# A change to a kernel

A Trainium2 kernel in Tile for eight cores. Each change is traced through the code before it is run; then its result is given, and at the end why.

## The reference

~~~python
import jax, jax.numpy as jnp
from jax import lax
import numpy as np
D_MODEL = 2048
BATCH = 1
SEQ = 1024
DEPTH = 1
D_MIX = D_MODEL
D_GMLP = D_MIX // 2
D_LRU = D_MIX - D_GMLP
CHUNK = 128
GMLP_HEAD_DIM = 128
N_GMLP_HEADS = D_GMLP // GMLP_HEAD_DIM
LRU_BLOCK = 128
N_LRU_BLOCKS = D_LRU // LRU_BLOCK
CONV_WIDTH = 4
LRU_C = 8.0
D_PLE = 256
EPS = 1e-6
D_IN_PROJ = 3 * D_GMLP + 2 * D_LRU
kernel_name = "hymba_gmlp_rglru_sandwich_ple"
def rmsnorm(x, g):
    xf = x.astype(jnp.float32)
    y = xf * lax.rsqrt(jnp.mean(xf * xf, axis=-1, keepdims=True) + EPS)
    return (y * g.astype(jnp.float32)).astype(x.dtype)
def layernorm(x, g, b):
    xf = x.astype(jnp.float32)
    mu = jnp.mean(xf, axis=-1, keepdims=True)
    xc = xf - mu
    y = xc * lax.rsqrt(jnp.mean(xc * xc, axis=-1, keepdims=True) + EPS)
    return (y * g.astype(jnp.float32) + b.astype(jnp.float32)).astype(x.dtype)
def gmlp_branch(u, v, ln_g, ln_b, w_s, b_s):
    bsz, s, _ = v.shape
    u = jax.nn.gelu(u)
    v = layernorm(jax.nn.gelu(v), ln_g, ln_b)
    vc = v.reshape(bsz, s // CHUNK, CHUNK, N_GMLP_HEADS, GMLP_HEAD_DIM)
    causal = jnp.tril(jnp.ones((CHUNK, CHUNK), dtype=bool))
    w = jnp.where(causal[None], w_s, jnp.zeros_like(w_s))
    mixed = jnp.einsum('hts,bcshd->bcthd', w, vc) + jnp.transpose(b_s)[None, None, :, :, None]
    return u * mixed.reshape(bsz, s, D_GMLP)
def _lin_rec_combine(left, right):
    a_l, b_l = left
    a_r, b_r = right
    return a_l * a_r, a_r * b_l + b_r
def rglru_branch(xb, conv_w, conv_b, w_a, b_a, w_x, b_x, lam):
    bsz, s, c = xb.shape
    xc = lax.conv_general_dilated(
        xb, conv_w, window_strides=(1,), padding=[(CONV_WIDTH - 1, 0)],
        dimension_numbers=('NWC', 'WIO', 'NWC'), feature_group_count=c) + conv_b
    xh = xc.reshape(bsz, s, N_LRU_BLOCKS, LRU_BLOCK)
    r = jax.nn.sigmoid(jnp.einsum('bshi,hij->bshj', xh, w_a) + b_a).reshape(bsz, s, c)
    i = jax.nn.sigmoid(jnp.einsum('bshi,hij->bshj', xh, w_x) + b_x).reshape(bsz, s, c)
    log_a = -LRU_C * r.astype(jnp.float32) * jax.nn.softplus(-lam.astype(jnp.float32))
    a = jnp.exp(log_a)
    mult = jnp.sqrt(-jnp.expm1(2.0 * log_a))
    is_first = (jnp.arange(s) == 0)[None, :, None]
    mult = jnp.where(is_first, jnp.ones_like(mult), mult)
    bt = mult * (i * xc).astype(jnp.float32)
    _, h = lax.associative_scan(_lin_rec_combine, (a, bt), axis=1)
    return h.astype(xb.dtype)
def setup_float32(seed: int = 0) -> dict:
    key = jax.random.key(0)
    ks = jax.random.split(key, 24)
    f32 = jnp.float32
    n = lambda k, shape, scale: jax.random.normal(k, shape, f32) * scale
    gain = lambda k, shape: 1.0 + 0.01 * jax.random.normal(k, shape, f32)
    x = jax.random.normal(ks[0], (BATCH, SEQ, D_MODEL), f32)
    p = jax.random.normal(ks[1], (DEPTH, BATCH, SEQ, D_PLE), f32)
    pre_g = gain(ks[2], (DEPTH, D_MODEL))
    w_in = n(ks[3], (DEPTH, D_MODEL, D_IN_PROJ), D_MODEL ** -0.5)
    gmlp_ln_g = gain(ks[4], (DEPTH, D_GMLP))
    gmlp_ln_b = n(ks[5], (DEPTH, D_GMLP), 0.01)
    gmlp_ws = n(ks[6], (DEPTH, N_GMLP_HEADS, CHUNK, CHUNK), CHUNK ** -0.5)
    gmlp_bs = gain(ks[7], (DEPTH, N_GMLP_HEADS, CHUNK))
    conv_w = n(ks[8], (DEPTH, CONV_WIDTH, 1, D_LRU), CONV_WIDTH ** -0.5)
    conv_b = n(ks[9], (DEPTH, D_LRU), 0.01)
    w_a = n(ks[10], (DEPTH, N_LRU_BLOCKS, LRU_BLOCK, LRU_BLOCK), LRU_BLOCK ** -0.5)
    b_a = n(ks[11], (DEPTH, N_LRU_BLOCKS, LRU_BLOCK), 0.01)
    w_x = n(ks[12], (DEPTH, N_LRU_BLOCKS, LRU_BLOCK, LRU_BLOCK), LRU_BLOCK ** -0.5)
    b_x = n(ks[13], (DEPTH, N_LRU_BLOCKS, LRU_BLOCK), 0.01)
    a0 = jax.random.uniform(ks[14], (DEPTH, D_LRU), f32, 0.9, 0.999)
    s0 = a0 ** (1.0 / LRU_C)
    lam = jnp.log(s0) - jnp.log1p(-s0)
    gmlp_out_g = gain(ks[15], (DEPTH, D_GMLP))
    lru_out_g = gain(ks[16], (DEPTH, D_LRU))
    w_out = n(ks[17], (DEPTH, D_MIX, D_MODEL), D_MIX ** -0.5)
    post_g = gain(ks[18], (DEPTH, D_MODEL))
    w_pe = n(ks[19], (DEPTH, D_PLE, D_MODEL), D_PLE ** -0.5)
    w_pg = n(ks[20], (DEPTH, D_MODEL, D_MODEL), D_MODEL ** -0.5)
    return {"x": x, "p": p, "pre_g": pre_g, "w_in": w_in, "gmlp_ln_g": gmlp_ln_g,
            "gmlp_ln_b": gmlp_ln_b, "gmlp_ws": gmlp_ws, "gmlp_bs": gmlp_bs,
            "conv_w": conv_w, "conv_b": conv_b, "w_a": w_a, "b_a": b_a, "w_x": w_x,
            "b_x": b_x, "lam": lam, "gmlp_out_g": gmlp_out_g, "lru_out_g": lru_out_g,
            "w_out": w_out, "post_g": post_g, "w_pe": w_pe, "w_pg": w_pg}
def reference_float32(x, p, pre_g, w_in, gmlp_ln_g, gmlp_ln_b, gmlp_ws, gmlp_bs, conv_w, conv_b,
              w_a, b_a, w_x, b_x, lam, gmlp_out_g, lru_out_g, w_out, post_g, w_pe, w_pg):
    h = x
    splits = [D_GMLP, 2 * D_GMLP, 3 * D_GMLP, 3 * D_GMLP + D_LRU]
    for l in range(DEPTH):
        hn = rmsnorm(h, pre_g[l])
        z = hn @ w_in[l]
        u, v, gate_a, xb, gate_b = jnp.split(z, splits, axis=-1)
        ya = gmlp_branch(u, v, gmlp_ln_g[l], gmlp_ln_b[l], gmlp_ws[l], gmlp_bs[l]) * jax.nn.silu(gate_a)
        yb = rglru_branch(xb, conv_w[l], conv_b[l], w_a[l], b_a[l], w_x[l], b_x[l], lam[l]) * jax.nn.silu(gate_b)
        y = jnp.concatenate([rmsnorm(ya, gmlp_out_g[l]), rmsnorm(yb, lru_out_g[l])], axis=-1)
        h = h + rmsnorm(y @ w_out[l], post_g[l])
        h = h + (p[l] @ w_pe[l]) * jax.nn.sigmoid(h @ w_pg[l])
    return h
_first_inputs = setup_float32
def setup_float32(seed=0):
    import zlib
    import numpy as np
    out = dict(_first_inputs(seed))
    spreads = {}
    factors = {'pre_g': 53.273,
     'gmlp_ln_g': 200.0,
     'gmlp_ln_b': 200.0,
     'gmlp_bs': 200.0,
     'b_a': 64.0,
     'b_x': 54.028,
     'gmlp_out_g': 200.0,
     'lru_out_g': 200.0,
     'post_g': 200.0,
     'conv_b': 29.205,
     'p': 3.674,
     'w_pe': 3.685,
     'w_pg': 5.263}
    for name, (base, spread) in spreads.items():
        noise = np.random.default_rng([zlib.crc32(name.encode()), seed]).standard_normal(out[name].shape)
        drawn = base * np.exp(spread * noise) if base else spread * noise
        out[name] = __import__('jax').numpy.asarray(drawn.astype(out[name].dtype))
    for name, factor in factors.items():
        out[name] = (out[name] * factor).astype(out[name].dtype)
    return out
_narrow_inputs = setup_float32
def setup_float32(seed=0):
    out = dict(_narrow_inputs(seed))
    wider = {'gmlp_ln_g': 12.0,
     'gmlp_ln_b': 12.0,
     'gmlp_bs': 10.88,
     'b_a': 3.78,
     'b_x': 3.71,
     'gmlp_out_g': 8.8,
     'lru_out_g': 8.5,
     'post_g': 6.13}
    for name, times in wider.items():
        mean = out[name].mean()
        out[name] = (mean + times * (out[name] - mean)).astype(out[name].dtype)
    return out
_drawn_inputs = setup_float32
def setup_float32(seed=0):
    import zlib
    import numpy as np
    out = dict(_drawn_inputs(seed))
    spreads = {}
    factors = {}
    for name, (base, spread) in spreads.items():
        noise = np.random.default_rng([zlib.crc32(name.encode()), seed]).standard_normal(out[name].shape)
        drawn = base * np.exp(spread * noise) if base else spread * noise
        out[name] = __import__('jax').numpy.asarray(drawn.astype(out[name].dtype))
    for name, factor in factors.items():
        out[name] = (out[name] * factor).astype(out[name].dtype)
    return out
def setup_inputs():
    return {k: jnp.asarray(v).astype(jnp.bfloat16) for k, v in setup_float32(0).items()}
def reference(**inputs):
    out = reference_float32(**{k: v.astype(jnp.float32) for k, v in inputs.items()})
    return jax.tree.map(lambda v: v.astype(jnp.bfloat16), out)
~~~

## The kernel

This version passes the check below.

~~~python
from contextlib import ExitStack
from concourse import bass, mybir
from concourse.libnrt import (
    PhysicalAddress,
    get_dma_mask_from_physical,
    logical_to_physical_core_id,
)
BF = mybir.dt.bfloat16
F32 = mybir.dt.float32
I32 = mybir.dt.int32
ACT = mybir.ActivationFunctionType
OP = mybir.AluOpType
AX = mybir.AxisListType
POOL = mybir.EngineType.Pool
GROUPS = [list(range(8))]
EPS = 1e-6
NODE = 128
ALL8 = ("core_a", "core_b", "hbm")
PAIR = ("core_a", "core_b")
def input_shard_spec():
    return {
        "p": (None, None, PAIR, None),
        "gmlp_ln_g": (None, ALL8),
        "gmlp_ln_b": (None, ALL8),
        "gmlp_ws": (None, ALL8, None, None),
        "gmlp_bs": (None, ALL8, None),
        "conv_w": (None, None, None, ALL8),
        "conv_b": (None, ALL8),
        "w_a": (None, ALL8, None, None),
        "b_a": (None, ALL8, None),
        "w_x": (None, ALL8, None, None),
        "b_x": (None, ALL8, None),
        "lam": (None, ALL8),
        "w_out": (None, None, "hbm"),
        "post_g": (None, "hbm"),
        "w_pe": (None, None, "hbm"),
        "w_pg": (None, None, "hbm"),
    }
def _peer(arm, rank):
    lg = arm.logical % NODE
    phys = logical_to_physical_core_id(lg - lg % 8 + rank, arm.node_id_4, trn_type="TRN2")
    pa = PhysicalAddress.from_phys(phys)
    mask = get_dma_mask_from_physical(arm.pa.phys, phys)
    return dict(pid=pa.pnc, routing_id=pa.rid, dma_engine_mask=mask)
def kernel(tc, ins, outs):
    nc = tc.nc
    V, S, G, T, Y = nc.vector, nc.scalar, nc.gpsimd, nc.tensor, nc.sync
    with ExitStack() as es:
        es.enter_context(tc.manual_schedule())
        _body(es, tc, ins, outs[0], nc, V, S, G, T, Y)
def _body(es, tc, ins, out, nc, V, S, G, T, Y):
    const = es.enter_context(tc.sbuf_pool(name="const", bufs=1))
    psum = es.enter_context(tc.psum_pool(name="psum", bufs=1))
    def P(bank, name, shape=(128, 512), dt=F32):
        return psum.tile(list(shape), dt, tag=f"b{bank}", name=name)
    H = [slice(0, 512), slice(512, 1024)]
    s1 = ExitStack()
    p1 = s1.enter_context(tc.sbuf_pool(name="p1", bufs=1))
    wk = s1.enter_context(tc.sbuf_pool(name="wk", bufs=2))
    rows_g = const.tile([16, 128], BF, name="rows_g")
    xR = [p1.tile([128, 1024], BF, name=f"xR{k}", tag="xR", bufs=6) for k in range(16)]
    xT = [p1.tile([128, 1024], BF, name=f"xT{k}") for k in range(16)]
    for k in range(16):
        Y.dma_start_transpose(out=xR[k][:], in_=ins["x"][0, :, k * 128 : (k + 1) * 128])
    pT = const.tile([128, 2, 256], BF, name="pT")
    wsT = const.tile([128, 128], BF, name="wsT")
    Y.dma_start_transpose(out=pT[:], in_=ins["p"][0, 0])
    Y.dma_start_transpose(out=wsT[:], in_=ins["gmlp_ws"][0, 0])
    SEG1 = (3, 1, 4)
    SEG2 = (2, 0)
    wi1 = [p1.tile([128, 4, 3, 128], BF, name=f"wi1_{q}") for q in range(4)]
    wi2 = [p1.tile([128, 16, 128], BF, name=f"wi2_{q}") for q in range(2)]
    wv = ins["w_in"][0].rearrange("(k p) (g h c) -> p k g h c", p=128, g=5, h=8)
    def win_src(pid, k0, k1, g):
        return wv[:, k0:k1, g, bass.ds(pid, 1), :].rearrange("p k h c -> p k (h c)")
    pid_s = S.partition_id()
    for j in (0, 2):
        S.dma_start(out=wi1[0][:, :, j, :], in_=win_src(pid_s, 0, 4, SEG1[j]))
    G.dma_start(out=rows_g[:], in_=ins["pre_g"][0].rearrange("(k c) -> k c", c=128))
    pid_g = G.partition_id()
    G.dma_start(out=wi1[0][:, :, 1, :], in_=win_src(pid_g, 0, 4, SEG1[1]))
    ident = const.tile([128, 128], BF, name="ident")
    G.memset(ident[:], 0.0)
    G.affine_select(
        out=ident[:], in_=ident[:], pattern=[[-1, 128]], compare_op=OP.not_equal,
        fill=1.0, base=0, channel_multiplier=1,
    )
    rows = const.tile([32, 128], BF, name="rows")
    wa = const.tile([128, 128], BF, name="wa")
    wx = const.tile([128, 128], BF, name="wx")
    bs_row = const.tile([1, 128], BF, name="bs_row")
    lnb = const.tile([128, 128], BF, name="lnb")
    smalls = [
        (rows[16:20, :], ins["conv_w"][0, :, 0, :]),
        (rows[20:21, :], ins["conv_b"][:, :]),
        (rows[21:22, :], ins["b_a"][0]),
        (rows[22:23, :], ins["b_x"][0]),
        (rows[23:24, :], ins["lam"][:, :]),
        (rows[24:25, :], ins["gmlp_ln_g"][:, :]),
        (rows[0:8, :], ins["gmlp_out_g"][0].rearrange("(k c) -> k c", c=128)),
        (rows[8:16, :], ins["lru_out_g"][0].rearrange("(k c) -> k c", c=128)),
        (wa[:], ins["w_a"][0, 0]),
        (wx[:], ins["w_x"][0, 0]),
        (bs_row[:], ins["gmlp_bs"][0]),
        (lnb[:], ins["gmlp_ln_b"][:, :].to_broadcast([128, 128])),
    ]
    touch = const.tile([1, 4], BF, name="touch")
    for q in range(1, 4):
        G.tensor_copy(touch[:, q : q + 1], xR[(0, 0, 3, 7)[q]][0:1, 0:1])
        for j, g in enumerate(SEG1):
            G.dma_start(out=wi1[q][:, :, j, :], in_=win_src(pid_g, 4 * q, 4 * q + 4, g))
        for dst, src in smalls[6 * (q - 1) : 6 * q]:
            G.dma_start(out=dst, in_=src)
    pid_y = Y.partition_id()
    hb_y = Y.snap(pid_y % 2)
    pr_y = Y.snap(pid_y // 2)
    oth_y = Y.snap(1 - hb_y)
    for q, g in enumerate(SEG2):
        for k0 in (0, 8):
            Y.dma_start(out=wi2[q][:, k0 : k0 + 8, :], in_=win_src(pid_y, k0, k0 + 8, g))
    wo = [const.tile([128, 4, 1024], BF, name=f"wo{q}") for q in range(4)]
    wpe = const.tile([128, 2, 1024], BF, name="wpe")
    xn = const.tile([128, 2, 1024], BF, name="xn")
    pg_b = const.tile([128, 1024], BF, name="pg_b")
    wov = ins["w_out"][0].rearrange("(k p) c -> p k c", p=128)
    Y.dma_start(out=wpe[:], in_=ins["w_pe"][0].rearrange("(k p) c -> p k c", p=128))
    for q in (2, 3, 0, 1):
        Y.dma_start(out=wo[q][:], in_=wov[:, 4 * q : 4 * q + 4, :])
    ones_d = const.tile([128, 128], BF, name="ones_d")
    V.memset(ones_d[:], 1.0 / 2048.0)
    one_col = const.tile([128, 1], BF, name="one_col")
    V.memset(one_col[:], 1.0 / 1024.0)
    eps_c = const.tile([128, 2], F32, name="eps_c")
    V.memset(eps_c[:, 0:1], EPS)
    V.memset(eps_c[:, 1:2], 1e-24)
    ones_row = const.tile([1, 128], BF, name="ones_row")
    V.memset(ones_row[:], 1.0)
    prg_ps = P(6, "prg_ps", (128, 16), BF)
    T.transpose(prg_ps[:], rows_g[:], ident[:16, :16])
    prg = const.tile([128, 16], F32, name="prg")
    V.tensor_copy(prg[:], prg_ps[:])
    acc = [[P(2 * j + h, f"acc{j}{h}") for h in range(2)] for j in range(3)]
    par = const.tile([128, 32], F32, name="par")
    hb = const.tile([128, 2], F32, name="hb")
    sp = const.tile([128, 8], F32, name="sp")
    warm = const.tile([128, 1], F32, name="warm")
    p4 = const.tile([128, 2], F32, name="p4")
    b2 = const.tile([128, 128], F32, name="b2")
    dg = const.tile([128, 4, 128], BF, name="dg")
    og_a = lambda r: par[:, r : r + 1]
    og_b = lambda r: par[:, 8 + r : 9 + r]
    cb = par[:, 20:21]
    lam = par[:, 23:24]
    lng = par[:, 24:25]
    def params(step):
        if step == 11:
            par_ps = P(7, "par_ps", (128, 32), BF)
            T.transpose(par_ps[:, :25], rows[:25, :], ident[:25, :25])
            V.tensor_copy(par[:, :25], par_ps[:, :25])
            V.tensor_scalar(hb[:], par[:, 21:23], 0.5, None, OP.mult)
            V.tensor_scalar(sp[:, 0:1], lam, -1.0, 0.0, OP.mult, OP.max)
            V.scalar_tensor_tensor(sp[:, 1:2], lam, -1.0, lam, OP.mult, OP.min)
            for i in range(4):
                V.tensor_scalar(dg[:, i], ident[:], par[:, 16 + i : 17 + i], None, OP.mult)
        elif step == 12:
            S.activation(sp[:, 2:3], sp[:, 1:2], ACT.Exp)
        elif step == 13:
            V.tensor_scalar(sp[:, 3:4], sp[:, 2:3], 1.0, None, OP.add)
            V.tensor_scalar(sp[:, 5:6], sp[:, 3:4], 1.0, None, OP.is_equal)
            V.tensor_scalar(sp[:, 6:7], sp[:, 3:4], 1.0, sp[:, 5:6], OP.subtract, OP.add)
            V.reciprocal(sp[:, 6:7], sp[:, 6:7])
            S.activation(sp[:, 4:5], sp[:, 3:4], ACT.Ln)
        elif step == 14:
            S.activation(warm[:], sp[:, 4:5], ACT.Abs_reciprocal_sqrt, bias=eps_c[:, 0:1])
            V.tensor_tensor(sp[:, 4:5], sp[:, 4:5], sp[:, 5:6], OP.add)
            V.tensor_tensor(sp[:, 4:5], sp[:, 4:5], sp[:, 6:7], OP.mult)
            V.scalar_tensor_tensor(sp[:, 4:5], sp[:, 4:5], sp[:, 2:3], sp[:, 0:1], OP.mult, OP.add)
            V.tensor_scalar(p4[:, 0:1], sp[:, 4:5], 4.0, None, OP.mult)
            V.tensor_scalar(p4[:, 1:2], sp[:, 4:5], -4.0, None, OP.mult)
    sq_lv = {}
    tops = []
    for k in range(16):
        q, kk = divmod(k, 4)
        V.tensor_scalar(xT[k][:], xR[k][:], prg[:, k : k + 1], None, OP.mult)
        for j in range(3):
            for h in range(2):
                T.matmul(acc[j][h][:], wi1[q][:, kk, j, :], xT[k][:, H[h]], start=k == 0, stop=k == 15)
        sq = wk.tile([128, 1024], BF, name="sq", tag="sq")
        S.activation(sq[:], xR[k][:], ACT.Square)
        params(k)
        cur, lv = sq, 0
        while lv < 3:
            if lv not in sq_lv:
                sq_lv[lv] = cur
                break
            other = sq_lv.pop(lv)
            nxt = wk.tile([128, 1024], BF, name="sqs", tag=("gx", "hs", "mx")[lv])
            V.tensor_tensor(nxt[:], other[:], cur[:], OP.add)
            cur, lv = nxt, lv + 1
        if lv == 3:
            tops.append(cur)
    G.affine_select(
        out=wsT[:], in_=wsT[:], pattern=[[1, 128]], compare_op=OP.is_ge,
        fill=0.0, base=0, channel_multiplier=-1,
    )
    b2_ps = P(7, "b2_ps", (128, 128))
    T.matmul(b2_ps[:], lnb[:], wsT[:], start=True, stop=False)
    T.matmul(b2_ps[:], ones_row[:], bs_row[:], start=False, stop=True)
    V.tensor_copy(b2[:], b2_ps[:])
    st_all = const.tile([128, 8, 16], F32, name="st_all")
    rB = const.tile([128, 8, 256], BF, name="rB")
    rA = const.tile([128, 8, 256], BF, name="rA")
    sendB = p1.tile([128, 4, 2, 256], BF, name="sendB")
    sendA = p1.tile([128, 4, 2, 256], BF, name="sendA")
    rs = p1.tile([128, 1024], F32, name="rs")
    xbp = p1.tile([128, 1027], BF, name="xbp")
    gv = p1.tile([128, 1024], BF, name="gv")
    gv2 = p1.tile([128, 1024], BF, name="gv2")
    v3 = lambda ap: ap.rearrange("p (a f) -> p a f", a=2)
    def mm16(ps, q, h, k0, k1):
        for k in range(k0, k1):
            T.matmul(ps[:], wi2[q][:, k, :], xT[k][:, H[h]], start=k == 0, stop=k == 15)
    def w5(name, tag=None, dt=F32, bufs=2):
        return wk.tile([128, 512], dt, name=name, tag=tag or name, bufs=bufs)
    with tc.collective(
        replica_groups=GROUPS, shared_outs=[st_all[:], rB[:], rA[:]], sems=3
    ) as cc:
        V.memset(xbp[:, 0:3], 0.0)
        ga = [P(6, "ga0"), None]
        up = [None, None]
        for h in range(2):
            mm16(ga[0], 0, 0, 4 * h, 4 * h + 4)
            ss = P(7, f"ss{h}")
            for i, t8 in enumerate(tops):
                T.matmul(ss[:], ones_d[:], t8[:, H[h]], start=i == 0, stop=i == 1)
            S.activation(rs[:, H[h]], ss[:], ACT.Abs_reciprocal_sqrt, bias=eps_c[:, 0:1])
        mm16(ga[0], 0, 0, 8, 16)
        ga[1] = P(7, "ga1")
        mm16(ga[1], 0, 1, 0, 6)
        zv, zb = [], []
        for h in range(2):
            z = w5("zv", "z", bufs=4)
            V.tensor_tensor(z[:], acc[1][h][:], rs[:, H[h]], OP.mult)
            zv.append(z)
            V.tensor_tensor(xbp[:, 3 + 512 * h : 515 + 512 * h], acc[0][h][:], rs[:, H[h]], OP.mult)
        st_ps = P(3, "st_ps", (128, 16))
        vT = P(2, "vT", (128, 1024), BF)
        cv = [None, None]
        xc, ti, gx, tb = ([None, None] for _ in range(4))
        for h in range(2):
            cv[h] = P(h, f"cv{h}")
            for i in range(4):
                T.matmul(cv[h][:], dg[:, i], xbp[:, 512 * h + i : 512 * h + i + 512], start=i == 0, stop=i == 3)
            S.activation(gv[:, H[h]], zv[h][:], ACT.Gelu_apprx_tanh)
            xc[h] = w5("xc", dt=BF)
            S.activation(xc[h][:], cv[h][:], ACT.Identity, bias=cb)
            V.tensor_tensor(gv2[:, H[h]], gv[:, H[h]], gv[:, H[h]], OP.mult)
            z = w5("zb", "z", bufs=4)
            V.tensor_tensor(z[:], acc[2][h][:], rs[:, H[h]], OP.mult)
            zb.append(z)
        for h in range(2):
            for b in range(4 * h, 4 * h + 4):
                sl = slice(128 * b, 128 * b + 128)
                T.transpose(vT[:, sl], gv[:, sl], ident[:])
                T.matmul(st_ps[:, b : b + 1], gv[:, sl], one_col[:], start=True, stop=True)
                T.matmul(st_ps[:, 8 + b : 9 + b], gv2[:, sl], one_col[:], start=True, stop=True)
        st = const.tile([128, 16], F32, name="st")
        V.tensor_copy(st[:], st_ps[:])
        inc = cc.remote_dma_broadcast_einops(
            st_all[:], st[:], remote_sem=cc.sems[0], repeat="R p c -> S p R c"
        )
        cc.wait_inc(cc.sems[0], inc, acquire=[st_all[:]])
        gr, gi = [None, None], [None, None]
        tr = wk.tile([128, 1024], F32, name="tr2", bufs=1)
        th = wk.tile([128, 1024], F32, name="th2", bufs=1)
        a = wk.tile([128, 1024], F32, name="a_", bufs=1)
        a2 = wk.tile([128, 1024], F32, name="a2_", bufs=1)
        for h in range(2):
            gr[h] = P((4, 0)[h], f"gr{h}")
            T.matmul(gr[h][:], wa[:], xc[h][:], start=True, stop=True)
            gi[h] = P((5, 1)[h], f"gi{h}")
            T.matmul(gi[h][:], wx[:], xc[h][:], start=True, stop=True)
        for h in range(2):
            S.activation(tr[:, H[h]], gr[h][:], ACT.Tanh, bias=hb[:, 0:1], scale=0.5)
            ti[h] = w5("ti")
            S.activation(ti[h][:], gi[h][:], ACT.Tanh, bias=hb[:, 1:2], scale=0.5)
        S.activation(th[:], tr[:], ACT.Tanh, bias=p4[:, 0:1], scale=p4[:, 0:1])
        for h in range(2):
            tb[h] = w5("tb", "tg", bufs=4)
            S.activation(tb[h][:], zb[h][:], ACT.Tanh, scale=0.5)
        for h in range(2):
            gx[h] = w5("gx")
            G.tensor_scalar(ti[h][:], ti[h][:], 1.0, None, OP.add)
            G.tensor_tensor(gx[h][:], ti[h][:], xc[h][:], OP.mult)
        mm16(ga[1], 0, 1, 6, 16)
        up[0] = P(3, "up0")
        mm16(up[0], 1, 0, 0, 16)
        s16 = const.tile([128, 16], F32, name="s16")
        ln = const.tile([128, 40], F32, name="ln")
        za, ta = [None, None], [None, None]
        def gate_z(h):
            za[h] = w5("za", "z", bufs=4)
            V.tensor_tensor(za[h][:], ga[h][:], rs[:, H[h]], OP.mult)
            ta[h] = w5("ta", "tg", bufs=4)
        gate_z(0)
        S.activation(a[:], tr[:], ACT.Exp, bias=p4[:, 1:2], scale=p4[:, 1:2])
        S.activation(a2[:], a[:], ACT.Square)
        S.activation(ta[0][:], za[0][:], ACT.Tanh, scale=0.5)
        V.tensor_reduce(s16[:], st_all[:].rearrange("p r c -> p c r"), AX.X, OP.add)
        var, y, xh, t = ln[:, 0:8], ln[:, 8:16], ln[:, 24:32], ln[:, 32:40]
        V.tensor_tensor(var, s16[:, 0:8], s16[:, 0:8], OP.mult)
        V.tensor_tensor(var, s16[:, 8:16], var, OP.subtract)
        V.tensor_scalar(var, var, 0.0, EPS, OP.max, OP.add)
        V.tensor_scalar(xh, var, -0.5, None, OP.mult)
        V.tensor_scalar(y.bitcast(I32), var.bitcast(I32), 1, None, OP.logical_shift_right)
        V.tensor_scalar(y.bitcast(I32), y.bitcast(I32), -1, 0x5F3759DF, OP.mult, OP.add)
        for _ in range(3):
            V.tensor_tensor(t, y, y, OP.mult)
            V.tensor_tensor(t, t, xh, OP.mult)
            V.scalar_tensor_tensor(y, t, 1.5, y, OP.add, OP.mult)
        V.scalar_tensor_tensor(ln[:, 16:24], s16[:, 0:8], -1.0, y, OP.mult, OP.mult)
        vh = wk.tile([128, 8, 128], BF, name="vh", bufs=1)
        for b in range(8):
            src = vT[:, 128 * b : 128 * b + 128]
            if b % 4 == 3:
                S.activation(
                    vh[:, b, :], src, ACT.Identity, scale=ln[:, 8 + b : 9 + b], bias=ln[:, 16 + b : 17 + b]
                )
            else:
                V.tensor_scalar(
                    vh[:, b, :], src, ln[:, 8 + b : 9 + b], ln[:, 16 + b : 17 + b], OP.mult, OP.add
                )
        V.scalar_tensor_tensor(a2[:], a2[:], 1.0, th[:], OP.add, OP.mult)
        V.memset(a2[:, 0:1], 1.0)
        gate_z(1)
        S.activation(ta[1][:], za[1][:], ACT.Tanh, scale=0.5)
        for h in range(2):
            S.activation(a2[:, H[h]], a2[:, H[h]], ACT.Sqrt)
        for h in range(2):
            G.tensor_scalar(ta[h][:], ta[h][:], 1.0, None, OP.add)
            G.tensor_tensor(ta[h][:], ta[h][:], za[h][:], OP.mult)
        mx = [None, None]
        for h in range(2):
            mp = P((2, 4)[h], f"mp{h}")
            for b in range(4):
                T.matmul(mp[:, 128 * b : 128 * b + 128], vh[:, 4 * h + b, :], wsT[:], start=True, stop=True)
            mx[h] = w5("mx")
            V.scalar_tensor_tensor(
                mx[h][:].rearrange("p (b t) -> p b t", b=4),
                mp[:].rearrange("p (b t) -> p b t", b=4), lng,
                b2[:, None, :].to_broadcast([128, 4, 128]), OP.mult, OP.add,
            )
        up[1] = P(6, "up1")
        mm16(up[1], 1, 1, 0, 16)
        for h in range(2):
            V.scalar_tensor_tensor(tb[h][:], tb[h][:], 1.0, zb[h][:], OP.add, OP.mult)
            G.tensor_tensor(mx[h][:], mx[h][:], ta[h][:], OP.mult)
        hprev = 0.0
        for h in range(2):
            V.tensor_tensor(gx[h][:], gx[h][:], a2[:, H[h]], OP.mult)
            hs = w5("hs")
            V.tensor_tensor_scan(hs[:], a[:, H[h]], gx[h][:], hprev, OP.mult, OP.add)
            hprev = hs[:, 511:512]
            V.scalar_tensor_tensor(
                sendB[:, 2 * h : 2 * h + 2, 0, :], v3(hs[:]), 0.25, v3(tb[h][:]), OP.mult, OP.mult
            )
            V.tensor_copy(sendB[:, 2 * h : 2 * h + 2, 1, :], sendB[:, 2 * h : 2 * h + 2, 0, :])
        inc = cc.remote_dma_broadcast_einops(
            rB[:], sendB[:].rearrange("p a b f -> p (a b) f"), remote_sem=cc.sems[1],
            rearrange="R p S f -> S p R f",
        )
        cc.wait_inc(cc.sems[1], inc, acquire=[rB[:]])
        for h in range(2):
            zu = w5("zu", "z", bufs=4)
            V.tensor_tensor(zu[:], up[h][:], rs[:, H[h]], OP.mult)
            S.activation(zu[:], zu[:], ACT.Gelu_apprx_tanh)
            V.scalar_tensor_tensor(
                sendA[:, 2 * h : 2 * h + 2, 0, :], v3(mx[h][:]), 0.5, v3(zu[:]), OP.mult, OP.mult
            )
            V.tensor_copy(sendA[:, 2 * h : 2 * h + 2, 1, :], sendA[:, 2 * h : 2 * h + 2, 0, :])
        inc = cc.remote_dma_broadcast_einops(
            rA[:], sendA[:].rearrange("p a b f -> p (a b) f"), remote_sem=cc.sems[2],
            rearrange="R p S f -> S p R f",
        )
        cc.wait_inc(cc.sems[2], inc, acquire=[rA[:]])
    s1.close()
    p2 = es.enter_context(tc.sbuf_pool(name="p2", bufs=1, reuse_waits="tile"))
    wgv = ins["w_pg"][0].rearrange("(h k p) c -> p h k c", p=128, h=2)
    Y.dma_start(
        out=xn[:],
        in_=ins["x"][0]
        .rearrange("(pr t p) (h c) -> p pr t h c", p=128, t=2, h=2)[
            :, bass.ds(pr_y, 1), :, bass.ds(hb_y, 1), :
        ]
        .rearrange("p pr t h c -> p (pr t) (h c)"),
    )
    Y.dma_start(out=pg_b[:], in_=ins["post_g"][:, :].to_broadcast([128, 1024]))
    gat = [[p2.tile([128, 8, 512], BF, name=f"gat{t}{n}") for n in range(2)] for t in range(2)]
    hO = [p2.tile([128, 8, 128], BF, name=f"hO{t}") for t in range(2)]
    sO = [p2.tile([128, 1], F32, name=f"sO{t}") for t in range(2)]
    pe = p2.tile([128, 2, 1024], BF, name="pe")
    PE_B = ((0, 1), (5, 7))
    for t in range(2):
        for n in range(2):
            pp = P(PE_B[t][n], "pp")
            for kk in range(2):
                T.matmul(
                    pp[:], pT[:, kk, 128 * t : 128 * t + 128], wpe[:, kk, 512 * n : 512 * n + 512],
                    start=kk == 0, stop=kk == 1,
                )
            S.copy(pe[:, t, 512 * n : 512 * n + 512], pp[:])
    sst = [P(6, "sstB", (128, 2)), None]
    yg = [p2.tile([128, 8, 256], BF, name=f"yg{i}") for i in range(2)]
    sc = [p2.tile([128, 2], F32, name=f"sc{i}") for i in range(2)]
    def recv_scale(i, r, og):
        for c in range(8):
            if c % 3 == 2:
                S.mul(yg[i][:, c], r[:, c], og(c))
            else:
                V.tensor_scalar(yg[i][:, c], r[:, c], og(c), None, OP.mult)
        sqr = p2.tile([128, 8, 256], BF, name=f"sqr{i}")
        V.tensor_tensor(sqr[:], r[:], r[:], OP.mult)
        return sqr
    def recv_stat(i, sqr):
        for t in range(2):
            for c in range(8):
                T.matmul(
                    sst[i][:, t : t + 1], sqr[:, c, 128 * t : 128 * t + 128], one_col[:],
                    start=c == 0, stop=c == 7,
                )
        S.activation(sc[i][:], sst[i][:], ACT.Abs_reciprocal_sqrt, bias=eps_c[:, 0:1])
    o = [p2.tile([128, 1024], F32, name=f"o{t}") for t in range(2)]
    part = [p2.tile([128, 4], F32, name=f"part{t}") for t in range(2)]
    hh = [p2.tile([128, 1024], BF, name=f"hh{t}") for t in range(2)]
    hT = [p2.tile([128, 8, 128], BF, name=f"hT{t}") for t in range(2)]
    YB_B = ((2, 3), (0, 1))
    YA_B = ((4, 5), (7, 6))
    tok = [slice(0, 128), slice(128, 256)]
    def mm8(ps, i, t, n):
        for c in range(8):
            T.matmul(
                ps[:], yg[i][:, c, tok[t]], wo[(2 - 2 * i) + c // 4][:, c % 4, 512 * n : 512 * n + 512],
                start=c == 0, stop=c == 7,
            )
    def part_b(t):
        res = []
        for n in range(2):
            pb = P(YB_B[t][n], f"pb{t}{n}")
            mm8(pb, 0, t, n)
            res.append(pb)
        return res
    def evac_b(t, pbs):
        for n in range(2):
            S.mul(o[t][:, H[n]], pbs[n][:], sc[0][:, t : t + 1])
    def part_a(t, between=None):
        pas = []
        for n in range(2):
            pa = P(YA_B[t][n], f"pa{t}{n}")
            mm8(pa, 1, t, n)
            pas.append(pa)
            if n == 0 and between:
                between()
        for n in range(2):
            V.scalar_tensor_tensor(o[t][:, H[n]], pas[n][:], sc[1][:, t : t + 1], o[t][:, H[n]], OP.mult, OP.add)
            junk = p2.tile([128, 512], BF, name="junk", tag="junk", bufs=2)
            S.activation(junk[:], o[t][:, H[n]], ACT.Square, accum_out=part[t][:, n : n + 1])
    sqrB = recv_scale(0, rB, og_b)
    pbA = part_b(0)
    recv_stat(0, sqrB)
    evac_b(0, pbA)
    sqrA = recv_scale(1, rA, og_a)
    wg = [p2.tile([128, 4, 1024], BF, name=f"wg{q}") for q in range(4)]
    V.memset(wg[0][:, 0, 0:1], 0.0)
    for q in range(4):
        Y.dma_start(
            out=wg[q][:],
            in_=wgv[:, bass.ds(hb_y if q < 2 else oth_y, 1), 4 * (q % 2) : 4 * (q % 2) + 4, :].rearrange(
                "p h k c -> p (h k) c"
            ),
        )
    def stat_a():
        sst[1] = P(6, "sstA", (128, 2))
        recv_stat(1, sqrA)
    part_a(0, stat_a)
    with tc.collective(
        replica_groups=GROUPS,
        shared_outs=[sO[0][:], sO[1][:], hO[0][:], hO[1][:]] + [g[:] for gg in gat for g in gg],
        sems=8,
    ) as cc:
        def to_pair(dst, src, i):
            for arm in tc.SwitchCoreId([POOL], n=NODE):
                cc.remote_dma(dst, src, remote_sem=cc.sems[i], **_peer(arm, (arm.logical % 8) ^ 1))
            cc.wait_inc(cc.sems[i], 16, acquire=[dst])
        def norm_send(t):
            V.tensor_tensor(part[t][:, 2:3], part[t][:, 0:1], part[t][:, 1:2], OP.add)
            to_pair(sO[t][:], part[t][:, 2:3], 2 * t)
            V.tensor_tensor(o[t][:], o[t][:], pg_b[:], OP.mult)
            V.tensor_tensor(part[t][:, 3:4], part[t][:, 2:3], sO[t][:], OP.add)
            S.activation(
                part[t][:, 3:4], part[t][:, 3:4], ACT.Abs_reciprocal_sqrt, bias=eps_c[:, 0:1], scale=1.0 / 2048.0
            )
            V.scalar_tensor_tensor(hh[t][:], o[t][:], part[t][:, 3:4], xn[:, t], OP.mult, OP.add)
        def transp(t):
            hp = P((2, 3)[t], f"hp{t}", (128, 1024), BF)
            for c in range(8):
                T.transpose(hp[:, 128 * c : 128 * c + 128], hh[t][:, 128 * c : 128 * c + 128], ident[:])
            V.tensor_copy(hT[t][:].rearrange("p a b -> p (a b)"), hp[:])
            to_pair(hO[t][:], hT[t][:], 2 * t + 1)
        PQ = ((4, 5), (0, 1))
        pq = [[None, None], [None, None]]
        def gate_mm(t, n, half):
            if half == 0:
                pq[t][n] = P(PQ[t][n], f"pq{t}{n}")
            src = hO[t] if half else hT[t]
            for c in range(8):
                T.matmul(
                    pq[t][n][:], src[:, c, :], wg[2 * half + c // 4][:, c % 4, H[n]],
                    start=half == 0 and c == 0, stop=half == 1 and c == 7,
                )
        ov = out[0].rearrange("(pr u p) (h m c) -> u h m p pr c", u=2, p=128, h=2, m=2)
        def finish(t, n):
            sg = p2.tile([128, 512], BF, name="sg", tag="sg", bufs=2)
            S.activation(sg[:], pq[t][n][:], ACT.Sigmoid)
            V.tensor_tensor(sg[:], sg[:], pe[:, t, H[n]], OP.mult)
            ob = p2.tile([128, 512], BF, name=f"ob{t}{n}")
            V.tensor_tensor(ob[:], sg[:], hh[t][:, H[n]], OP.add)
            i = 4 + 2 * t + n
            g = gat[t][n]
            for arm in tc.SwitchCoreId([POOL], n=NODE):
                r = arm.logical % 8
                cc.remote_dma(g[:, r, :], ob[:], remote_sem=cc.sems[i], **_peer(arm, 0))
                if r == 0:
                    cc.wait_inc(cc.sems[i], 4 * 16 + 4 * 8, acquire=[g[:]])
            for hf in range(2):
                Y.dma_start(
                    out=ov[t, hf, n],
                    in_=g[:].rearrange("p (pr h) c -> p pr h c", h=2)[:, :, hf, :],
                    cond=(pid_y == 0),
                )
        norm_send(0)
        pbB = part_b(1)
        evac_b(1, pbB)
        part_a(1)
        transp(0)
        norm_send(1)
        gate_mm(0, 0, 0)
        gate_mm(0, 1, 0)
        gate_mm(0, 0, 1)
        gate_mm(0, 1, 1)
        finish(0, 0)
        transp(1)
        finish(0, 1)
        gate_mm(1, 0, 0)
        gate_mm(1, 1, 0)
        gate_mm(1, 0, 1)
        finish(1, 0)
        gate_mm(1, 1, 1)
        finish(1, 1)
~~~

## The check

Each version is built for the chip and then run in the instruction-level simulator with its race detector on. The run must end, and the outputs must be finite and agree with the reference within bounds. A version can fail by a data race, a semaphore race, a deadlock, NaN or inf, wrong values, a read of memory that it has not written, or a refusal by the build. The simulator fills memory that was never written with NaN and refuses most reads of bytes that still belong to an earlier tile. Tile gives a tile its slot at its first write; tiles of one tag take their slots in the order in which the code first writes them, while other ready work may be reordered; a deadlock over slots is found when the kernel is built.

## Change 1, to the kernel above

~~~diff
--- before.py
+++ after.py
@@ -54,21 +54,30 @@
     def P(bank, name, shape=(128, 512), dt=F32):
         return psum.tile(list(shape), dt, tag=f"b{bank}", name=name)
     H = [slice(0, 512), slice(512, 1024)]
+    w8 = es.enter_context(tc.sbuf_pool(name="w8", bufs=1, reuse_waits="tile"))
     s1 = ExitStack()
     p1 = s1.enter_context(tc.sbuf_pool(name="p1", bufs=1))
     wk = s1.enter_context(tc.sbuf_pool(name="wk", bufs=2))
     rows_g = const.tile([16, 128], BF, name="rows_g")
-    xR = [p1.tile([128, 1024], BF, name=f"xR{k}", tag="xR", bufs=6) for k in range(16)]
+    big = lambda i, name: w8.tile([128, 4, 1024], BF, tag=f"w8_{i}", name=name)
+    raw = [big(i, f"raw{i}") for i in range(2)]
+    xR = [raw[k // 4 % 2][:, k % 4] for k in range(16)]
     xT = [p1.tile([128, 1024], BF, name=f"xT{k}") for k in range(16)]
     for k in range(16):
-        Y.dma_start_transpose(out=xR[k][:], in_=ins["x"][0, :, k * 128 : (k + 1) * 128])
+        Y.dma_start_transpose(out=xR[k], in_=ins["x"][0, :, k * 128 : (k + 1) * 128])
     pT = const.tile([128, 2, 256], BF, name="pT")
     wsT = const.tile([128, 128], BF, name="wsT")
     Y.dma_start_transpose(out=pT[:], in_=ins["p"][0, 0])
     Y.dma_start_transpose(out=wsT[:], in_=ins["gmlp_ws"][0, 0])
     SEG1 = (3, 1, 4)
     SEG2 = (2, 0)
-    wi1 = [p1.tile([128, 4, 3, 128], BF, name=f"wi1_{q}") for q in range(4)]
+    wi1t = [big(2 + i, f"wi1t{i}") for i in range(2)]
+    wi1 = [
+        wi1t[q // 2][:, 2 * (q % 2) : 2 * (q % 2) + 2].rearrange("p a f -> p (a f)")[:, :1536].rearrange(
+            "p (k g c) -> p k g c", k=4, g=3
+        )
+        for q in range(4)
+    ]
     wi2 = [p1.tile([128, 16, 128], BF, name=f"wi2_{q}") for q in range(2)]
     wv = ins["w_in"][0].rearrange("(k p) (g h c) -> p k g h c", p=128, g=5, h=8)
     def win_src(pid, k0, k1, g):
@@ -105,12 +114,15 @@
         (lnb[:], ins["gmlp_ln_b"][:, :].to_broadcast([128, 128])),
     ]
     touch = const.tile([1, 4], BF, name="touch")
+    for dst, src in smalls[:6]:
+        G.dma_start(out=dst, in_=src)
     for q in range(1, 4):
         G.tensor_copy(touch[:, q : q + 1], xR[(0, 0, 3, 7)[q]][0:1, 0:1])
         for j, g in enumerate(SEG1):
             G.dma_start(out=wi1[q][:, :, j, :], in_=win_src(pid_g, 4 * q, 4 * q + 4, g))
-        for dst, src in smalls[6 * (q - 1) : 6 * q]:
-            G.dma_start(out=dst, in_=src)
+        if q > 1:
+            for dst, src in smalls[6 + 3 * (q - 2) : 9 + 3 * (q - 2)]:
+                G.dma_start(out=dst, in_=src)
     pid_y = Y.partition_id()
     hb_y = Y.snap(pid_y % 2)
     pr_y = Y.snap(pid_y // 2)
@@ -153,52 +165,59 @@
     lam = par[:, 23:24]
     lng = par[:, 24:25]
     def params(step):
-        if step == 11:
-            par_ps = P(7, "par_ps", (128, 32), BF)
+        if step == 4:
             T.transpose(par_ps[:, :25], rows[:25, :], ident[:25, :25])
+        elif step == 8:
             V.tensor_copy(par[:, :25], par_ps[:, :25])
             V.tensor_scalar(hb[:], par[:, 21:23], 0.5, None, OP.mult)
             V.tensor_scalar(sp[:, 0:1], lam, -1.0, 0.0, OP.mult, OP.max)
             V.scalar_tensor_tensor(sp[:, 1:2], lam, -1.0, lam, OP.mult, OP.min)
+            S.activation(sp[:, 2:3], sp[:, 1:2], ACT.Exp)
+        elif step == 9:
             for i in range(4):
                 V.tensor_scalar(dg[:, i], ident[:], par[:, 16 + i : 17 + i], None, OP.mult)
-        elif step == 12:
-            S.activation(sp[:, 2:3], sp[:, 1:2], ACT.Exp)
-        elif step == 13:
+        elif step == 10:
             V.tensor_scalar(sp[:, 3:4], sp[:, 2:3], 1.0, None, OP.add)
             V.tensor_scalar(sp[:, 5:6], sp[:, 3:4], 1.0, None, OP.is_equal)
             V.tensor_scalar(sp[:, 6:7], sp[:, 3:4], 1.0, sp[:, 5:6], OP.subtract, OP.add)
             V.reciprocal(sp[:, 6:7], sp[:, 6:7])
             S.activation(sp[:, 4:5], sp[:, 3:4], ACT.Ln)
-        elif step == 14:
+        elif step == 12:
             S.activation(warm[:], sp[:, 4:5], ACT.Abs_reciprocal_sqrt, bias=eps_c[:, 0:1])
             V.tensor_tensor(sp[:, 4:5], sp[:, 4:5], sp[:, 5:6], OP.add)
             V.tensor_tensor(sp[:, 4:5], sp[:, 4:5], sp[:, 6:7], OP.mult)
             V.scalar_tensor_tensor(sp[:, 4:5], sp[:, 4:5], sp[:, 2:3], sp[:, 0:1], OP.mult, OP.add)
             V.tensor_scalar(p4[:, 0:1], sp[:, 4:5], 4.0, None, OP.mult)
             V.tensor_scalar(p4[:, 1:2], sp[:, 4:5], -4.0, None, OP.mult)
+    par_ps = P(7, "par_ps", (128, 32), BF)
     sq_lv = {}
     tops = []
-    for k in range(16):
-        q, kk = divmod(k, 4)
-        V.tensor_scalar(xT[k][:], xR[k][:], prg[:, k : k + 1], None, OP.mult)
-        for j in range(3):
-            for h in range(2):
-                T.matmul(acc[j][h][:], wi1[q][:, kk, j, :], xT[k][:, H[h]], start=k == 0, stop=k == 15)
-        sq = wk.tile([128, 1024], BF, name="sq", tag="sq")
-        S.activation(sq[:], xR[k][:], ACT.Square)
-        params(k)
-        cur, lv = sq, 0
+    sqs = {}
+    def tree(k):
+        cur, lv = sqs.pop(k), 0
         while lv < 3:
             if lv not in sq_lv:
                 sq_lv[lv] = cur
-                break
+                return
             other = sq_lv.pop(lv)
             nxt = wk.tile([128, 1024], BF, name="sqs", tag=("gx", "hs", "mx")[lv])
             V.tensor_tensor(nxt[:], other[:], cur[:], OP.add)
             cur, lv = nxt, lv + 1
-        if lv == 3:
-            tops.append(cur)
+        tops.append(cur)
+    LAG = 2
+    for k in range(16):
+        q, kk = divmod(k, 4)
+        V.tensor_scalar(xT[k][:], xR[k], prg[:, k : k + 1], None, OP.mult)
+        for j in range(3):
+            for h in range(2):
+                T.matmul(acc[j][h][:], wi1[q][:, kk, j, :], xT[k][:, H[h]], start=k == 0, stop=k == 15)
+        sqs[k] = wk.tile([128, 1024], BF, name="sq", tag="z", bufs=4)
+        S.activation(sqs[k][:], xR[k], ACT.Square)
+        if k >= LAG:
+            tree(k - LAG)
+        params(k)
+    for k in range(16 - LAG, 16):
+        tree(k)
     G.affine_select(
         out=wsT[:], in_=wsT[:], pattern=[[1, 128]], compare_op=OP.is_ge,
         fill=0.0, base=0, channel_multiplier=-1,
@@ -207,6 +226,15 @@
     T.matmul(b2_ps[:], lnb[:], wsT[:], start=True, stop=False)
     T.matmul(b2_ps[:], ones_row[:], bs_row[:], start=False, stop=True)
     V.tensor_copy(b2[:], b2_ps[:])
+    wgv = ins["w_pg"][0].rearrange("(h k p) c -> p h k c", p=128, h=2)
+    def load_wg():
+        for q in range(4):
+            Y.dma_start(
+                out=wg[q][:],
+                in_=wgv[:, bass.ds(hb_y if q < 2 else oth_y, 1), 4 * (q % 2) : 4 * (q % 2) + 4, :].rearrange(
+                    "p h k c -> p (h k) c"
+                ),
+            )
     st_all = const.tile([128, 8, 16], F32, name="st_all")
     rB = const.tile([128, 8, 256], BF, name="rB")
     rA = const.tile([128, 8, 256], BF, name="rA")
@@ -236,7 +264,6 @@
             S.activation(rs[:, H[h]], ss[:], ACT.Abs_reciprocal_sqrt, bias=eps_c[:, 0:1])
         mm16(ga[0], 0, 0, 8, 16)
         ga[1] = P(7, "ga1")
-        mm16(ga[1], 0, 1, 0, 6)
         zv, zb = [], []
         for h in range(2):
             z = w5("zv", "z", bufs=4)
@@ -251,6 +278,7 @@
             cv[h] = P(h, f"cv{h}")
             for i in range(4):
                 T.matmul(cv[h][:], dg[:, i], xbp[:, 512 * h + i : 512 * h + i + 512], start=i == 0, stop=i == 3)
+            mm16(ga[1], 0, 1, 4 * h, 4 * h + 4)
             S.activation(gv[:, H[h]], zv[h][:], ACT.Gelu_apprx_tanh)
             xc[h] = w5("xc", dt=BF)
             S.activation(xc[h][:], cv[h][:], ACT.Identity, bias=cb)
@@ -286,15 +314,14 @@
             S.activation(ti[h][:], gi[h][:], ACT.Tanh, bias=hb[:, 1:2], scale=0.5)
         S.activation(th[:], tr[:], ACT.Tanh, bias=p4[:, 0:1], scale=p4[:, 0:1])
         for h in range(2):
-            tb[h] = w5("tb", "tg", bufs=4)
-            S.activation(tb[h][:], zb[h][:], ACT.Tanh, scale=0.5)
-        for h in range(2):
             gx[h] = w5("gx")
             G.tensor_scalar(ti[h][:], ti[h][:], 1.0, None, OP.add)
             G.tensor_tensor(gx[h][:], ti[h][:], xc[h][:], OP.mult)
-        mm16(ga[1], 0, 1, 6, 16)
+        mm16(ga[1], 0, 1, 8, 16)
         up[0] = P(3, "up0")
         mm16(up[0], 1, 0, 0, 16)
+        up[1] = P(6, "up1")
+        mm16(up[1], 1, 1, 0, 8)
         s16 = const.tile([128, 16], F32, name="s16")
         ln = const.tile([128, 40], F32, name="ln")
         za, ta = [None, None], [None, None]
@@ -305,8 +332,14 @@
         gate_z(0)
         S.activation(a[:], tr[:], ACT.Exp, bias=p4[:, 1:2], scale=p4[:, 1:2])
         S.activation(a2[:], a[:], ACT.Square)
+        for h in range(2):
+            tb[h] = w5("tb", "tg", bufs=4)
+            S.activation(tb[h][:], zb[h][:], ACT.Tanh, scale=0.5)
         S.activation(ta[0][:], za[0][:], ACT.Tanh, scale=0.5)
+        wg = [big(i, f"wg{i}") for i in range(4)]
         V.tensor_reduce(s16[:], st_all[:].rearrange("p r c -> p c r"), AX.X, OP.add)
+        V.tensor_copy(wg[0][:, 0, 0:1], s16[:, 0:1])
+        load_wg()
         var, y, xh, t = ln[:, 0:8], ln[:, 8:16], ln[:, 24:32], ln[:, 32:40]
         V.tensor_tensor(var, s16[:, 0:8], s16[:, 0:8], OP.mult)
         V.tensor_tensor(var, s16[:, 8:16], var, OP.subtract)
@@ -314,28 +347,27 @@
         V.tensor_scalar(xh, var, -0.5, None, OP.mult)
         V.tensor_scalar(y.bitcast(I32), var.bitcast(I32), 1, None, OP.logical_shift_right)
         V.tensor_scalar(y.bitcast(I32), y.bitcast(I32), -1, 0x5F3759DF, OP.mult, OP.add)
-        for _ in range(3):
+        for _ in range(2):
             V.tensor_tensor(t, y, y, OP.mult)
             V.tensor_tensor(t, t, xh, OP.mult)
             V.scalar_tensor_tensor(y, t, 1.5, y, OP.add, OP.mult)
         V.scalar_tensor_tensor(ln[:, 16:24], s16[:, 0:8], -1.0, y, OP.mult, OP.mult)
         vh = wk.tile([128, 8, 128], BF, name="vh", bufs=1)
         for b in range(8):
-            src = vT[:, 128 * b : 128 * b + 128]
-            if b % 4 == 3:
-                S.activation(
-                    vh[:, b, :], src, ACT.Identity, scale=ln[:, 8 + b : 9 + b], bias=ln[:, 16 + b : 17 + b]
-                )
-            else:
-                V.tensor_scalar(
-                    vh[:, b, :], src, ln[:, 8 + b : 9 + b], ln[:, 16 + b : 17 + b], OP.mult, OP.add
-                )
+            V.tensor_scalar(
+                vh[:, b, :], vT[:, 128 * b : 128 * b + 128], ln[:, 8 + b : 9 + b],
+                ln[:, 16 + b : 17 + b], OP.mult, OP.add,
+            )
         V.scalar_tensor_tensor(a2[:], a2[:], 1.0, th[:], OP.add, OP.mult)
         V.memset(a2[:, 0:1], 1.0)
         gate_z(1)
+        for h in range(2):
+            S.activation(a2[:, H[h]], a2[:, H[h]], ACT.Sqrt)
+        for i in (2, 3):
+            S.mul(wo[3][:, i], wo[3][:, i], og_b(4 + i))
+        for i in range(4):
+            G.tensor_scalar(wo[2][:, i], wo[2][:, i], og_b(i), None, OP.mult)
         S.activation(ta[1][:], za[1][:], ACT.Tanh, scale=0.5)
-        for h in range(2):
-            S.activation(a2[:, H[h]], a2[:, H[h]], ACT.Sqrt)
         for h in range(2):
             G.tensor_scalar(ta[h][:], ta[h][:], 1.0, None, OP.add)
             G.tensor_tensor(ta[h][:], ta[h][:], za[h][:], OP.mult)
@@ -350,11 +382,17 @@
                 mp[:].rearrange("p (b t) -> p b t", b=4), lng,
                 b2[:, None, :].to_broadcast([128, 4, 128]), OP.mult, OP.add,
             )
-        up[1] = P(6, "up1")
-        mm16(up[1], 1, 1, 0, 16)
+        mm16(up[1], 1, 1, 8, 16)
         for h in range(2):
             V.scalar_tensor_tensor(tb[h][:], tb[h][:], 1.0, zb[h][:], OP.add, OP.mult)
             G.tensor_tensor(mx[h][:], mx[h][:], ta[h][:], OP.mult)
+        for i in range(2):
+            G.tensor_scalar(wo[3][:, i], wo[3][:, i], og_b(4 + i), None, OP.mult)
+        zu = []
+        for h in range(2):
+            zu.append(w5("zu", "z", bufs=4))
+        V.tensor_tensor(zu[0][:], up[0][:], rs[:, H[0]], OP.mult)
+        S.activation(zu[0][:], zu[0][:], ACT.Gelu_apprx_tanh)
         hprev = 0.0
         for h in range(2):
             V.tensor_tensor(gx[h][:], gx[h][:], a2[:, H[h]], OP.mult)
@@ -371,11 +409,11 @@
         )
         cc.wait_inc(cc.sems[1], inc, acquire=[rB[:]])
         for h in range(2):
-            zu = w5("zu", "z", bufs=4)
-            V.tensor_tensor(zu[:], up[h][:], rs[:, H[h]], OP.mult)
-            S.activation(zu[:], zu[:], ACT.Gelu_apprx_tanh)
+            if h:
+                V.tensor_tensor(zu[h][:], up[h][:], rs[:, H[h]], OP.mult)
+                S.activation(zu[h][:], zu[h][:], ACT.Gelu_apprx_tanh)
             V.scalar_tensor_tensor(
-                sendA[:, 2 * h : 2 * h + 2, 0, :], v3(mx[h][:]), 0.5, v3(zu[:]), OP.mult, OP.mult
+                sendA[:, 2 * h : 2 * h + 2, 0, :], v3(mx[h][:]), 0.5, v3(zu[h][:]), OP.mult, OP.mult
             )
             V.tensor_copy(sendA[:, 2 * h : 2 * h + 2, 1, :], sendA[:, 2 * h : 2 * h + 2, 0, :])
         inc = cc.remote_dma_broadcast_einops(
@@ -385,7 +423,6 @@
         cc.wait_inc(cc.sems[2], inc, acquire=[rA[:]])
     s1.close()
     p2 = es.enter_context(tc.sbuf_pool(name="p2", bufs=1, reuse_waits="tile"))
-    wgv = ins["w_pg"][0].rearrange("(h k p) c -> p h k c", p=128, h=2)
     Y.dma_start(
         out=xn[:],
         in_=ins["x"][0]
@@ -410,10 +447,10 @@
                 )
             S.copy(pe[:, t, 512 * n : 512 * n + 512], pp[:])
     sst = [P(6, "sstB", (128, 2)), None]
-    yg = [p2.tile([128, 8, 256], BF, name=f"yg{i}") for i in range(2)]
+    yg = [rB, p2.tile([128, 8, 256], BF, name="ygA")]
     sc = [p2.tile([128, 2], F32, name=f"sc{i}") for i in range(2)]
     def recv_scale(i, r, og):
-        for c in range(8):
+        for c in range(8) if og else ():
             if c % 3 == 2:
                 S.mul(yg[i][:, c], r[:, c], og(c))
             else:
@@ -464,20 +501,11 @@
             V.scalar_tensor_tensor(o[t][:, H[n]], pas[n][:], sc[1][:, t : t + 1], o[t][:, H[n]], OP.mult, OP.add)
             junk = p2.tile([128, 512], BF, name="junk", tag="junk", bufs=2)
             S.activation(junk[:], o[t][:, H[n]], ACT.Square, accum_out=part[t][:, n : n + 1])
-    sqrB = recv_scale(0, rB, og_b)
+    sqrB = recv_scale(0, rB, None)
     pbA = part_b(0)
     recv_stat(0, sqrB)
     evac_b(0, pbA)
     sqrA = recv_scale(1, rA, og_a)
-    wg = [p2.tile([128, 4, 1024], BF, name=f"wg{q}") for q in range(4)]
-    V.memset(wg[0][:, 0, 0:1], 0.0)
-    for q in range(4):
-        Y.dma_start(
-            out=wg[q][:],
-            in_=wgv[:, bass.ds(hb_y if q < 2 else oth_y, 1), 4 * (q % 2) : 4 * (q % 2) + 4, :].rearrange(
-                "p h k c -> p (h k) c"
-            ),
-        )
     def stat_a():
         sst[1] = P(6, "sstA", (128, 2))
         recv_stat(1, sqrA)
~~~

### Trace

1. Hunks in order.
 - Pool `w8`, tags `w8_0..3`, tiles [128,4,1024] BF. `raw` has two tiles. `xR[k]` becomes a slice of one of them, where it had been sixteen tiles of tag "xR", bufs=6.
 - `wi1` becomes four views inside two `w8` tiles.
 - `smalls` DMAs are regrouped 6/3/3.
 - `params` steps move; `par_ps` in bank 7 is named before the loop. Squares take tag "z"; the tree lags by 2.
 - `load_wg` and `wgv` move into stage 1.
 - `mm16` on `ga[1]` is split 0–4, 4–8, 8–16; `up[1]` (bank 6) starts early.
 - `tb` moves after `a2`. `wg` takes tags `w8_0..3`. Newton runs twice.
 - `vh` is all on Vector. `wo[2]` and `wo[3]` are scaled by `og_b`; `zu[0]` moves early.
 - Stage 2: `yg[0]` is `rB`, and the old `wg` load is removed.

2. The raw tiles. `xR = [raw[k // 4 % 2][:, k % 4] for k in range(16)]`.
 - k=0 gives raw0 row 0; k=3 gives raw0 row 3.
 - k=4 gives raw1 row 0; k=7 gives raw1 row 3.
 - k=8 gives raw0 row 0 again; k=15 gives raw1 row 3 again.
 Sixteen chunks of 2048 bytes need 32 KiB, and the two tiles hold 16 KiB.

3. What separates chunk 0 from chunk 8? The writers are one loop: `for k in range(16): Y.dma_start_transpose(out=xR[k], ...)`. All sixteen are written in the code before any reader. The first readers are the `touch` copies, then `V.tensor_scalar(xT[k][:], xR[k], ...)` and `S.activation(sqs[k][:], xR[k], ACT.Square)`.
 In the earlier version `xR[6]` was a distinct tile taking the slot of `xR[0]`, so its write waited for the release of `xR[0]`, which depends on all accessors, later ones included. Now `xR[0]` and `xR[8]` are the same bytes of the same live tile, with no tile change between them. Dependencies within a tile follow access history in code order: write 0, write 8, then read 0. The second write is a write-after-write on the first, and the read depends on the second.

4. Running the main loop.
 - Trip k=0: `xR[0]` holds x columns 1024–1151 (chunk 8). `xT[0]` is chunk 8 times `prg[:, 0:1]`, multiplied into rows 0–127 of `w_in`.
 - Trip k=7: `xR[7]` holds chunk 15.
 - Trip k=8: chunk 8 again, this time with its own gain and weights.
 - Trip k=15: chunk 15, correct.
 So `acc`, and later `ga` and `up` through `xT`, replace half of the contraction by unrelated columns. The square sum becomes twice that of chunks 8–15. Everything stays finite, since the data are real x values, but z is wrong by an amount of its own order. Columns of random x do not cancel this.

5. Would this show first as a race? The overlapping writes are on one queue and one tile, so ordinary tile tracking orders write 8 after write 0, and the readers after both. No foreign tile is involved, so the bytes still belong to `raw0`. No unwritten bytes are read either: rows 0–3 of both tiles are fully written. A hang from it is also excluded, as no transpose waits on a reader.

6. Slots of tag "z", bufs=4: do they deadlock? sq4 at k=4 needs sq0, which `tree(1)` reads at k=3. sq6 at k=6 needs sq2, read by `tree(3)` at k=5. After sq15 come zv0, zv1, zb0, zb1, each needing one of sq12–15, all read by `tree(13)` or `tree(15)` before that. za0 and za1 follow the Gelu reads of zv. zu0 follows the `tb[h]` product that reads zb0. Sizes agree: 1024 BF and 512 F32 are both 2048 bytes. Tag "tg" is first written tb0, tb1, ta0, ta1, so nothing cycles.

7. Bank 6: `up[1]` is written before `gate_z(0)` reads `ga[0]` in code order. Tensor must stand until Vector finishes that read. Does Vector stand on a later matmul before then? `gate_z(0)` needs `ga[0]`, complete after `mm16(ga[0], 0, 0, 8, 16)`, and `rs`, complete with `ss`. Both precede on the Tensor queue, so progress holds. Bank 7 runs `prg`-independent `par_ps`, `b2_ps`, ss0, ss1, ga1, each read before the next is needed.

8. `wg` over `raw` and `wi1t`: a new tile per tag, first written by `V.tensor_copy(wg[0][:, 0, 0:1], ...)` and the four DMAs. The last readers of the old tiles are in the k loop, so they are released well before. The closure over `wg` is bound before `load_wg()` is called.

9. Scaling of `wo`: `mm8` with i=0 uses `wo[2 + c // 4][:, c % 4]`. Rows 0–3 of `wo[2]` take `og_b(0..3)`. `wo[3]` rows 2, 3 take `og_b(6)`, `og_b(7)` on Scalar, and rows 0, 1 take `og_b(4)`, `og_b(5)` on GpSimd. All eight are covered once, in SBUF, which GpSimd may access. `sqrB` still squares unscaled `rB`, as the norm needs.

10. Remaining places. `ga[1]` covers 0–4, 4–8, 8–16 once each. `smalls` covers 6+3+3=12. The `wi1` view takes 1536 of 2048 elements and q=0..3 are disjoint. Two Newton steps leave roughly 5e-6 relative error. Space: const about 56, p1 58, wk 52 and w8 32 KiB make about 198 KiB, below the roughly 208 KiB that the Trainium skill's SBUF page gives as usable.

11. Weighing: the only fault found is in steps 2–4, and it holds on every schedule because code order itself places both writes before the first read. The build and the run should finish, and the comparison with the reference should then miss by far. The forecast is finite wrong values.

Verdict before the run: it gives wrong values (chance of passing: 4 in 100).

### Result

The version gave wrong values.

~~~text
AssertionError: relative error 1.187210e+00 > 2e-2
assert 1.187209585595471 < 0.02
~~~

## Trying a fix

Steps 2 to 4 found this fault: `raw[k // 4 % 2]` puts chunks 0–7 and 8–15 on the same live bytes. The relative error 1.187 against 2e-2 is the size they forecast. Four tiles, two per tag, restore the wait for readers.

~~~diff
--- before.py
+++ after.py
@@ -61,6 +61,6 @@
     rows_g = const.tile([16, 128], BF, name="rows_g")
     big = lambda i, name: w8.tile([128, 4, 1024], BF, tag=f"w8_{i}", name=name)
-    raw = [big(i, f"raw{i}") for i in range(2)]
-    xR = [raw[k // 4 % 2][:, k % 4] for k in range(16)]
+    raw = [big(i % 2, f"raw{i}") for i in range(4)]
+    xR = [raw[k // 4][:, k % 4] for k in range(16)]
     xT = [p1.tile([128, 1024], BF, name=f"xT{k}") for k in range(16)]
     for k in range(16):
~~~

`raw2` takes the slot of `raw0` only after trips 0–3 and the `touch` copies have read it; `raw3` likewise follows `raw1`. Those readers need `rows_g`, `ident` and `wi1`, none loaded behind the held Sync queue, so no cycle appears. Space is unchanged, as both generations share tags `w8_0` and `w8_1`. `wg` then follows `raw2` and `raw3`. The remaining risk is a numerical or ordering fault that the wrong values hid. Chance of passing: 88 in 100.

The patched version passed the check.

The run confirms that the deadlock and slot doubts did not come true in the build or the simulator; the patched version was not run on a chip. The patch cures the fault and keeps both shared pages of 16 KiB in all. It gives up release by single chunk: chunk 8 waits for chunks 0–3 and the `touch` copies on them. The two `wi1t` tiles load each view once and need no such mending. The try named `wi1` among the needs of the readers of `raw0` and `raw1`; they do not read it, since only the matmuls on `xT` do, and the finding of no cycle is unchanged. No run tested the other hunks alone.

## Why change 1 failed

The deciding rule is how Tile tracks one tile: dependencies follow code order, and a second write to a slice of the same tile brings no slot wait, so a reader placed after both writes gets the last one. Before the change, `tag="xR", bufs=6` made sixteen distinct tiles, so each reuse waited for the old tile's release. A chip would compute the same wrong values, since the program itself orders both writes before the read (not run).

The trace in hindsight. Steps 2 and 3 decided it, and step 4 carried it to the values correctly: chunk 8 starts at column 8 × 128 = 1024, and k = 7 holds chunk 15.

Recounted: the "z" slots of step 6, the `wo` rows of step 9, and the space of step 10 (about 56 + 58 + 52 + 32 = 198 KiB) all agree with the code.

The failing run reached the comparison, as steps 5 and 11 expected. The patched version keeps the early `up[1]`, the `wo` scaling, the two Newton steps and the `wg` reuse, and it passed with them together in the simulator.

To carry over. When a change turns separate pool tiles into slices of a shared tile chosen by a modulo index, check that every second write of a slice comes after the last read of the first in code order, because no slot release separates them any more.
